# Layer with FFN, LRU and attention mixer, and second FFN

A Trainium2 kernel in Tile, and a series of changes to it. Each change is traced through the code, then its result is given.

The kernel runs one layer over 512 tokens of width 1024: a gated FFN, a mixer with a linear recurrence and attention, and a second gated FFN. Each fp32 operand of a weight product is split into a rounded F32R high part and a low remainder, and `pe` sums high by high, high by low and low by high into PSUM banks. `sync` loads most raw weights into the `raw` slots, `act`, `dve` and `pool` make the high and low parts, and the `Weights` queue keeps this work a few units ahead of the matmuls. Tags with fixed slot counts hold the working tiles: `t2k` in SBUF, `bank` in PSUM, `w` for scratch. Semaphores derived from each tile's reads and writes order the engines.

## The inputs

The reference program's inputs, by name, type and shape:

~~~text
x: float32 [1, 512, 1024]
ffn1_pre_g: float32 [1, 1024]
ffn1_w_gu: float32 [1, 1024, 5632]
ffn1_w_down: float32 [1, 2816, 1024]
ffn1_post_g: float32 [1, 1024]
mix_pre_g: float32 [1, 1024]
w_in: float32 [1, 1024, 1792]
conv_w: float32 [1, 4, 512]
conv_b: float32 [1, 512]
w_rg: float32 [1, 8, 64, 64]
b_rg: float32 [1, 512]
w_ig: float32 [1, 8, 64, 64]
b_ig: float32 [1, 512]
lru_lambda: float32 [1, 512]
sinks: float32 [1, 8]
g_lru_out: float32 [1, 512]
g_attn_out: float32 [1, 512]
w_o: float32 [1, 1024, 1024]
mix_post_g: float32 [1, 1024]
ffn2_pre_g: float32 [1, 1024]
ffn2_w_gu: float32 [1, 1024, 5632]
ffn2_w_down: float32 [1, 2816, 1024]
ffn2_post_g: float32 [1, 1024]
~~~

## The kernel

This version passes the check below. Parts that the changes do not touch are left out, as marked.

~~~python
from contextlib import ExitStack
import concourse.bass as bass
import concourse.tile as tile
from concourse import mybir
from concourse.masks import make_identity
from concourse._compat import with_exitstack
F32 = mybir.dt.float32
F32R = mybir.dt.float32r
U8 = mybir.dt.uint8
AF = mybir.ActivationFunctionType
ALU = mybir.AluOpType
AX = mybir.AxisListType
P = 128
T = 512
NB = T // P
D = 1024
KD = D // P
F = 2816
FC = F // P
C = 512
KC = C // P
HD = 64
EPS = 1e-6
LRU_C = 8.0
MASK_VALUE = -1e30
NT2K = 38
NW = 8
NWS = 6
NRAW = 5
CLASSIC1, CLASSIC2 = 4, 6
PUMPS = [(2, 1)] * 8 + [(2, 0), (1, 0), (4, 0)]
FILLS = {1: 4, 2: 5, 4: 5, 5: 5, 7: 5}
WARM = 6
AHEAD = 4
LATE = 3
BEFORE = 1
ROWS = [
    ("ffn1_post_g", KD), ("mix_pre_g", KD), ("mix_post_g", KD), ("ffn2_pre_g", KD),
    ("conv_w", 4 * KC), ("conv_b", KC), ("b_rg", KC), ("b_ig", KC), ("lru_lambda", KC),
    ("g_lru_out", KC), ("g_attn_out", KC),
]
class Weights:
    def __init__(self):
        self.raws, self.tiles, self.left, self.units = [], {}, [], []
        self.loaded = self.rounded = self.split = self.taken = 0
        self.ready, self.todo, self.owed = {}, [], []
    def raw(self, load):
        self.raws.append(load)
        self.left.append(0)
        return len(self.raws) - 1
    def unit(self, raw, cast, low, pre=None, first=False):
        self.units.append((raw, cast, low, pre, first))
        self.left[raw] += 1
    def load(self, n=1):
        for _ in range(n):
            self.load_one()
    def load_one(self):
# ... lines 58 to 67 left out
    def fill(self, n, early=False):
        while self.split < min(self.taken + n, len(self.units)):
            if self.rounded == self.split:
                self.round()
            if early and self.rounded == self.split + 1 < len(self.units) and self.units[self.rounded][4]:
                self.round()
            raw, _, low, _, _ = self.units[self.split]
            low(self.tiles[raw], *self.ready[self.split])
            self.split += 1
            self.left[raw] -= 1
            if not self.left[raw]:
                if self.owed:
                    self.owed.pop(0)()
                else:
                    self.load()
            if early and self.rounded == self.split:
                self.round()
    def later(self, n, fn, *args):
        self.todo.append((self.taken + n, fn, args))
    def take(self, ahead=AHEAD, early=False):
        self.fill(1 + ahead, early or ahead >= AHEAD)
        self.taken += 1
        todo, self.todo = self.todo, []
        for i, fn, args in todo:
            if i <= self.taken:
                fn(*args)
            else:
                self.todo.append((i, fn, args))
        return self.ready.pop(self.taken - 1)
@with_exitstack
def tile_layer(ctx: ExitStack, tc: tile.TileContext, out: bass.AP, **ins: bass.AP):
    nc = tc.nc
    pe, dve, act, pool, sync = nc.tensor, nc.vector, nc.scalar, nc.gpsimd, nc.sync
    const = ctx.enter_context(tc.tile_pool(name="const", bufs=1))
    big = ctx.enter_context(tc.tile_pool(name="big", bufs=1))
    wpool = ctx.enter_context(tc.tile_pool(name="wpool", bufs=1))
    tmp = ctx.enter_context(tc.tile_pool(name="tmp", bufs=2))
    small = ctx.enter_context(tc.tile_pool(name="small", bufs=4))
    psum = ctx.enter_context(tc.tile_pool(name="psum", bufs=8, space=bass.MemoryType.PSUM))
    hbm = ctx.enter_context(tc.tile_pool(name="hbm", bufs=1, space=bass.MemoryType.DRAM))
    E = mybir.EngineType
    ctx.enter_context(tc.manual_schedule(engines={E.PE, E.DVE, E.Activation, E.Pool, E.SP}))
    ALL = slice(0, T)
    HALF = [slice(0, T // 2), slice(T // 2, T)]
    HALF_D = [slice(0, T), slice(T, D)]
    SIDE = [slice(0, HD), slice(HD, P)]
    def bank(name):
        return psum.tile([P, T], F32, tag="bank", name=name)
    def t2k(name, dt=F32):
        return big.tile([P, T], dt, tag="t2k", name=name, bufs=NT2K)
    spare = []
    def fours(name, dt):
        t = big.tile([P, NB * T], dt, tag="z", name=name, bufs=2)
        return [t[:, i * T:(i + 1) * T] for i in range(NB)]
    def acc_tile(name):
        return tmp.tile([P, T], F32, tag="acc", name=name, bufs=3)
    def r_tile(name):
        return big.tile([P, T], F32, tag="R", name=name)
    def wide(name):
        return big.tile([P, NB * T], F32, tag="z", name=name, bufs=2)
    def wt(name, w=T, dt=F32):
        return tmp.tile([P, w], dt, tag="w", name=name, bufs=NW)
    W = Weights()
    w1, w2, w_in, w_o = ins["ffn1_w_gu"], ins["ffn2_w_gu"], ins["w_in"], ins["w_o"]
    def load_raw(srcs, nk, w, name):
        raw = wpool.tile([P, nk * w], F32, tag="raw", name=f"raw_{name}", bufs=NRAW).rearrange("p (k c) -> p k c", k=nk)
        o = 0
        for src in srcs:
            n = src.shape[1]
            sync.dma_start(raw[:, :, o:o + n], src.rearrange("(k p) c -> p k c", p=P))
            o += n
        return raw
    class Deferred:
        def tensor_sub(self, *args):
            self.args = args
        def run(self):
            dve.tensor_sub(*self.args)
    class Shared:
        parts = slice(0, KD // 2), slice(KD // 2, KD)
        def tensor_sub(self, lo, x, hi):
            for eng, ks in zip((dve, pool), self.parts):
                eng.tensor_sub(lo[:, ks], x[:, ks], hi[:, ks])
    deferred, shared = Deferred(), Shared()
    def w_tiles(nk, c, name):
        return (wpool.tile([P, nk, c], F32R, tag="whi", name=f"whi_{name}", bufs=NWS),
                wpool.tile([P, nk, c], F32R, tag="wlo", name=f"wlo_{name}", bufs=NWS))
    def add_unit(r, part, nk, c, name, low=dve):
        def two(t, like):
            return t.rearrange("p k (i d) -> p k i d", i=2) if len(like.shape) == 4 else t
# ... lines 157 to 161 left out
        def take_low(raw, hi, lo):
            x = part(raw)
            low.tensor_sub(two(lo, x), x, two(hi.bitcast(F32), x))
        W.unit(r, cast, take_low)
    def add_pair(srcs, nk, name, low=(dve, dve)):
        r = W.raw(lambda: load_raw(srcs, nk, 2 * P, name))
        return [lambda j=j: add_unit(r, lambda raw: raw[:, :, j * P:(j + 1) * P], nk, P, f"{name}{j}", low[j]) for j in range(2)]
    def add_cols(src, c, nk, name, r0=0, low=(dve, dve)):
        return add_pair([src[0, r0 * P:(r0 + nk) * P, c * P:(c + 2) * P]], nk, f"{name}{c}_", low)
# ... lines 171 to 182 left out
        def of(block):
            return W.tiles[block[0]][:, :, block[1]]
# ... lines 185 to 190 left out
            def low(raw, hi, lo):
                dve.tensor_sub(lo, of(block), hi.bitcast(F32))
            W.unit(block[0], cast, low, pre)
        def combine(fn, o, x, y):
            return lambda: fn(of(o), of(x), of(y))
# ... lines 196 to 203 left out
        def srcs(half, q):
            r = half * (D // 2) + q * 2 * P
            return [w_gu[0, r:r + 2 * P, o + f * P:o + (f + 4) * P] for o in (0, F)]
        rx, ry = ([W.raw(lambda half=half, q=q: load_raw(srcs(half, q), 2, 8 * P, f"{name}{'xy'[half]}{f}{q}_")) for q in range(2)] for half in range(2))
        gate, up = slice(0, T), slice(T, 2 * T)
        def of(block):
            return W.tiles[block[0]][:, :, block[1]]
# ... lines 211 to 215 left out
            def low(raw, hi, lo):
                dve.tensor_sub(lo, of(block), hi.bitcast(F32))
            W.unit(block[0], cast, low, pre, True)
        def combine(fn, o, x, y):
            def run():
                assert max(o[0], x[0], y[0]) < W.loaded
                fn(of(o), of(x), of(y))
# ... lines 223 to 229 left out
    def add_seven_down(wd, f, name):
        rx, ry = (W.raw(lambda i=i: load_raw([wd[0, (f + k) * P:(f + k + 2) * P, HALF_D[i]] for k in (0, 2)], 2, D, f"{name}{'yx'[i]}d{f}_")) for i in (1, 0))
        first, second = HALF_D
        b11, b21, b12, b22 = (ry, first), (ry, second), (rx, first), (rx, second)
        def of(block):
            return W.tiles[block[0]][:, :, block[1]]
        def unit(block, n, pre=None):
            def cast(raw):
                hi, lo = w_tiles(2, T, f"{name}d{n}{f}_")
                act.copy(hi, of(block))
                return hi, lo
            def low(raw, hi, lo):
                dve.tensor_sub(lo, of(block), hi.bitcast(F32))
            W.unit(block[0], cast, low, pre)
        def combine(fn, o, x, y):
            def run():
                assert max(o[0], x[0], y[0]) < W.loaded
                fn(of(o), of(x), of(y))
# ... lines 248 to 254 left out
        unit(b11, "v")
    for add in add_pair([w1[0, :, o + P:o + 2 * P] for o in (0, F)], KD, "second", (dve, pool)):
        add()
    GROUPS1 = [(0, 4), (4, 8), (8, 12), (12, 16), (16, 22)]
    for g, (f0, f1) in enumerate(GROUPS1):
        if g == 0:
            for f in range(2, f1, 2):
                add_gate_up(w1, f, "a")
            for dh in range(2):
                r = W.raw(lambda dh=dh: load_raw([ins["ffn1_w_down"][0, :f1 * P, HALF_D[dh]]], f1, T, f"ad0{dh}"))
# ... lines 265 to 267 left out
        else:
            add_octo(w1, f0, "a")
            if g > 1:
                add_seven_down(ins["ffn1_w_down"], GROUPS1[g - 1][0], "a")
            if f1 < FC:
                continue
            add_quad(w1, f0 + 4, "a")
        for c in range(0, KD, 2):
            for add in add_cols(ins["ffn1_w_down"], c, f1 - f0, f"ad{g}", f0):
# ... lines 277 to 313 left out
        r = W.raw(lambda: load_raw([ins["ffn2_w_down"][0, f * P:(f + 2) * P, :]], 2, D, f"br{f}"))
        for dh, sl in enumerate(HALF_D):
            def cast(raw, dh=dh, sl=sl):
                hi, lo = w_tiles(2, T, f"br{f}{dh}")
                act.activation(hi, raw[:, :, sl], AF.Copy, scale=-1.0 if dh else 1.0)
                return hi, lo
            def low(raw, hi, lo, dh=dh, sl=sl):
                if dh:
                    dve.scalar_tensor_tensor(lo, raw[:, :, sl], -1.0, hi.bitcast(F32), op0=ALU.mult, op1=ALU.subtract)
                else:
                    dve.tensor_sub(lo, raw[:, :, sl], hi.bitcast(F32))
            W.unit(r, cast, low)
    for f in range(f0, f1, 2):
        add_rows(f)
    def rows_of(name):
        a = ins[name]
        return a[0].rearrange("w (c p) -> (w c) p", p=P) if name == "conv_w" else a[0].rearrange("(c p) -> c p", p=P)
    xn = [[t2k(f"xn{b}{hf}") for hf in range(2)] for b in range(NB)]
    rows_t = t2k("rows")
    g1rows = rows_t[:KD, P:2 * P]
    first_raw = {}
    def load_x(half, hf):
        for b in (2 * half, 2 * half + 1):
            sync.dma_start(xn[b][hf], ins["x"][0, b * P:(b + 1) * P, hf * T:(hf + 1) * T])
    for i in range(2):
        load_x(0, i)
        for o in (0, F):
            r = first_raw[o, i] = t2k(f"first{o}{i}").rearrange("p (k c) -> p k c", k=4)
            sync.dma_start(r, w1[0, i * T:(i + 1) * T, o:o + P].rearrange("(k p) c -> p k c", p=P))
    W.load()
    for i in range(2):
        load_x(1, i)
    n_rows = sum(n for _, n in ROWS)
    rows = rows_t[:n_rows, :P]
    col_of, r0 = {}, 0
    W.load()
    for name, n in ROWS:
        if name in ("b_rg", "b_ig"):
            j = name == "b_ig"
            for i, nm in enumerate(("b_rg", "b_ig")):
                sync.dma_start(rows[r0:r0 + n, SIDE[(i + j) % 2]], rows_of(nm)[:, SIDE[j]])
        else:
            sync.dma_start(rows[r0:r0 + n, :], rows_of(name))
        col_of[name] = (r0, n)
        r0 += n
    sinks = const.tile([P, 8], F32, name="sinks")
    sync.dma_start(sinks, ins["sinks"][0:1, :].to_broadcast([P, 8]))
    ident = const.tile([P, P], F32, name="ident")
    make_identity(nc, ident)
    pool.dma_start(g1rows, rows_of("ffn1_pre_g"))
    def filled(name, w, value):
        t = const.tile([P, w], F32, name=name)
        dve.memset(t, value)
        return t
    ones = const.tile([P, P], F32R, name="ones")
    dve.memset(ones.bitcast(F32), 1.0)
    mean_d = filled("mean_d", 1, 1.0 / D)
    mean_c = filled("mean_c", 1, 1.0 / C)
    eps = filled("eps", 1, EPS)
    eps4 = filled("eps4", 1, 4 * EPS)
    dummy = const.tile([P, 1], F32, name="dummy")
    def preload(func):
        act.activation(dummy, eps, func)
    cols = const.tile([P, n_rows], F32, name="cols")
    half_g = const.tile([P, KD], F32, name="half_g")
    nsink = const.tile([P, 8], F32, name="nsink")
    def colrange(name):
        lo, n = col_of[name]
        return cols[:, lo:lo + n]
    def col(name, i):
        return colrange(name)[:, i:i + 1]
    def make_cols():
        cols_ps = bank("cols_ps")
        pe.transpose(cols_ps[:, :n_rows], rows, ident[:n_rows, :n_rows])
        dve.tensor_copy(cols, cols_ps[:, :n_rows])
        dve.tensor_scalar(half_g, colrange("ffn1_post_g"), 0.5, None, op0=ALU.mult)
        dve.tensor_scalar(nsink, sinks, -1.0, None, op0=ALU.mult)
    def mm3(ps, w, k, x, start, stop):
        (hi, lo), (xh, xl) = w, x
        pe.matmul(ps, hi[:, k, :], xh, start=start, stop=False)
        pe.matmul(ps, hi[:, k, :], xl, start=False, stop=False)
        pe.matmul(ps, lo[:, k, :], xh, start=False, stop=stop)
    def product(w, xs, sl=ALL, name="", hooks=()):
        ps = bank(name)
        hooks = dict(hooks)
# ... lines 399 to 402 left out
        return ps
    def k_high(ws, banks, xs, sl, ks, goes_on=False):
        for k in ks:
            xh = xs[k][0][:, sl]
            for (hi, lo), ps in zip(ws, banks):
                pe.matmul(ps[:, sl], hi[:, k, :], xh, start=k == 0 and not goes_on, stop=False, skip_group_check=True)
                pe.matmul(ps[:, sl], lo[:, k, :], xh, start=False, stop=False, skip_group_check=True)
    def k_low(ws, banks, xs, sl, by_k=False):
        n = len(xs)
        each = [(w, k) for k in range(n) for w in zip(ws, banks)] if by_k else [(w, k) for w in zip(ws, banks) for k in range(n)]
        for ((hi, _), ps), k in each:
            pe.matmul(ps[:, sl], hi[:, k, :], xs[k][1][:, sl], start=False, stop=k == n - 1, skip_group_check=True)
    def square(src, sl, name, scale=1.0):
        sq = wt(f"sq_{name}")[:, sl]
        act.activation(sq, src, AF.Square, scale=scale)
        return sq
    v4 = lambda t: t.rearrange("p (a b) -> p a b", a=NB)
    class InvRms:
        def __init__(self, accs, mean, half, name, eps=eps):
            self.accs, self.mean, self.half, self.name, self.eps = accs, mean, half, name, eps
        def stats(self):
            self.ps = ps = bank(f"rms_{self.name}")
            self.dg = []
            for i in range(2):
                b = 2 * self.half + i
                for j, a in enumerate(self.accs):
                    pe.matmul(ps[:, i:i + 1], a[:, b * P:(b + 1) * P], self.mean, start=j == 0, stop=j == len(self.accs) - 1)
            self.invert(ps[:, :2])
        def invert(self, ms, scale=1.0):
            n = self.name
            rms = small.tile([P, 2], F32, tag="rms", name=f"rms_s{n}")
            act.activation(rms, ms, AF.Sqrt, bias=self.eps, scale=scale)
            rs = small.tile([P, 2], F32, tag="rs", name=f"rs_{n}")
            dve.reciprocal(rs, rms)
            split = self.half == 1
            factors, w = [rs], ones.bitcast(F32)
            if split:
                high = small.tile([P, NB], F32R, tag="rh4", name=f"rh4_{n}", bufs=1)[:, :2]
                low = small.tile([P, NB], F32, tag="rl4", name=f"rl4_{n}", bufs=1)[:, :2]
                dve.tensor_copy(high, rs)
                dve.tensor_sub(low, rs, high.bitcast(F32))
                factors, w = [rs, low], ones
            t = wt(f"dg_{n}", T, F32R if split else F32)
            for sl, r in zip(HALF, factors):
                dve.tensor_tensor(t[:, sl].rearrange("p (a b) -> p a b", a=2), ident.unsqueeze(1).to_broadcast([P, 2, P]),
                                  r.unsqueeze(2).to_broadcast([P, 2, P]), op=ALU.mult)
                self.dg.append((w, t[:, sl]))
        def spread(self):
            o = self.ps[:, T // 2:]
            for i, (w, d) in enumerate(self.dg):
                pe.matmul(o, w, d, start=i == 0, stop=i == len(self.dg) - 1)
            return o
    class InvRmsRows:
        def __init__(self, acc, mean, name):
            self.acc, self.mean, self.name = acc, mean, name
        def stats(self):
            self.ps = ps = bank(f"rms_{self.name}")
            for b in range(NB):
                pe.matmul(ps[:, b:b + 1], self.acc[:, b * P:(b + 1) * P], self.mean, start=True, stop=True)
            self.invert(ps[:, :NB])
        def invert(self, ms, scale=1.0):
            n = self.name
            rms, rs, low = (small.tile([P, NB], F32, tag=t, name=f"{t}_{n}", bufs=1) for t in ("rms4", "rs4", "rl4"))
            high = small.tile([P, NB], F32R, tag="rh4", name=f"rh4_{n}", bufs=1)
# ... lines 467 to 471 left out
            for d, r in zip(self.dg, (rs, low)):
                dve.tensor_tensor(v4(d), ident.unsqueeze(1).to_broadcast([P, NB, P]), r.unsqueeze(2).to_broadcast([P, NB, P]), op=ALU.mult)
        def spread(self):
            for i, d in enumerate(self.dg):
                pe.matmul(self.ps, ones, d, start=i == 0, stop=i == 1)
            return self.ps
    def stream():
        xs = [wpool.tile([P, 4 * T], F32, tag="raw", name=f"xT{i}", bufs=NRAW) for i in range(2)]
        return xs, [x[:, c * T:(c + 1) * T] for x in xs for c in range(4)]
    x_tiles, xT = stream()
    xT_hbm = [hbm.tile([P, 4 * T], F32, name=f"xT_hbm{i}") for i in range(2)]
    def x_parts(name):
        return [(t2k(f"xh_{name}{c}", F32R), t2k(f"xl_{name}{c}", F32R)) for c in range(KD)]
    def x_high(x, src, gain, sl):
        act.activation(x[0][:, sl], src, AF.Copy, scale=gain)
    def x_low(x, src, gain, sl):
        dve.scalar_tensor_tensor(x[1][:, sl], src, gain, x[0].bitcast(F32)[:, sl], op0=ALU.mult, op1=ALU.subtract)
    def dealt(t, s=slice(0, 2)):
        return t.rearrange("p (i b n) -> p b i n", b=NB, n=32)[:, 2 * s.start:2 * s.stop]
    def in_turn(t):
        return t.rearrange("p (b i n) -> p b i n", i=NB, n=32)
    def sides(t):
        t = t.rearrange("p (i s m) -> p s i m", s=2, m=64)
        return t[:, 0], t[:, 1]
    class Next:
        def __init__(self, name, pre=None, gain=None):
# ... lines 498 to 501 left out
            self.acc = tmp.tile([P, T], F32, tag="acc", name=f"acc_n{name}", bufs=3)
            self.rms = InvRmsRows(self.acc, mean_d, f"n{name}")
            self.R = None
        def high(self, c, h):
            x_high(self.xs[c], xT[c][:, HALF[h]], col(self.pre, c), HALF[h])
        def low(self, c, sl):
            x_low(self.xs[c], xT[c][:, sl], col(self.pre, c), sl)
        def sum_squares(self):
            for c in range(KD):
                if c == 0:
                    act.activation(self.acc, xT[c], AF.Square)
                else:
                    dve.tensor_add(self.acc, self.acc, square(xT[c], ALL, f"n{self.name}{c}"))
        def stats(self):
            self.rms.stats()
        def spread(self):
            if self.R is None:
                self.R = big.tile([P, T], F32, tag="R", name=f"R_{self.name}")
                act.copy(self.R, self.rms.spread())
        def sums(self, k):
            n = f"{self.name}{k}"
            xa, xb, t13, t24 = (wt(f"{s}_{n}") for s in ("xa", "xb", "ta", "tb"))
            b11 = t2k(f"b11_{n}", F32R)
            highs = [t2k(f"{s}h_{n}", F32R) for s in ("b2", "t13", "t24")]
            for x, c in ((xa, k), (xb, k + 4)):
                dve.scalar_tensor_tensor(x, xT[c], self.gain(c), self.R, op0=ALU.mult, op1=ALU.mult)
            (al, ar), (bl, br), (t1, t3), (t2, t4) = (sides(x) for x in (xa, xb, t13, t24))
            act.copy(in_turn(b11[:, HALF[0]]), dealt(xa, slice(0, 1)))
            dve.tensor_sub(t1, ar, al)
            dve.tensor_sub(t3, br, ar)
            dve.tensor_sub(t2, br, t1)
            dve.tensor_sub(t4, bl, t2)
            for h, x in zip(highs, (xb, t13, t24)):
                act.copy(in_turn(h), dealt(x))
            self.made = n, xa, b11, highs, (xb, t13, t24)
        def lows(self, k):
            n, xa, b11, highs, xs = self.made
            l, r = HALF
            dve.tensor_sub(in_turn(b11[:, r]), dealt(xa, slice(0, 1)), in_turn(b11.bitcast(F32)[:, l]))
            self.t["b11", k] = b11[:, l], b11[:, r]
            for s, h, x, names in zip(("b2", "t13", "t24"), highs, xs, (("b21", "b22"), ("t1", "t3"), ("t2", "t4"))):
                lo = t2k(f"{s}l_{n}", F32R)
                dve.tensor_sub(in_turn(lo), dealt(x), in_turn(h.bitcast(F32)))
                for i, m in enumerate(names):
                    self.t[m, k] = h[:, HALF[i]], lo[:, HALF[i]]
    class Residual:
        def __init__(self, name, gain):
            self.name, self.gain, self.two = name, gain, False
            self.ys = [None] * KD
            self.acc, self.acc2 = (tmp.tile([P, T], F32, tag="acc", name=f"acc{i}_{name}", bufs=3) for i in "ab")
            self.rms = [InvRms([self.acc2], mean_d, h, f"{name}{h}") for h in range(2)]
        def chunk(self, c, ps, part=None, eng=pool, first=None):
            if part is not None:
                (dve.tensor_sub if c >= KD // 2 else dve.tensor_add)(part, ps, part)
# ... lines 556 to 563 left out
            else:
                eng.tensor_add(acc, acc, square(part, ALL, f"{self.name}{c}"))
        def late(self, c, ps, part, h):
            sl = HALF[h]
            if part is not None:
# ... lines 569 to 574 left out
        def late_square(self, c, h):
            self.sq = square(self.ys[c][:, HALF[h]], HALF[h], f"{self.name}{c}{h}")
        def late_add(self, h, first):
            sl = HALF[h]
            if first and not self.two:
# ... lines 580 to 584 left out
        def scale(self, c, h, bc):
            y = self.ys[c][:, HALF[h]]
            dve.scalar_tensor_tensor(y, y, self.gain(c), bc, op0=ALU.mult, op1=ALU.mult)
        def add(self, c, h):
            sl = HALF[h]
            (pool if c % 2 else dve).tensor_add(xT[c][:, sl], self.ys[c][:, sl], xT[c][:, sl])
    def boundary(res, late, xs, parts, nxt, name):
        for i, (c, w) in enumerate(late):
# ... lines 593 to 596 left out
            W.fill((2, 3, 3)[i])
        def steps(ks, h, bc):
            for k in ks:
                res.scale(k, h, bc)
# ... lines 601 to 604 left out
        bcs = [None, None]
        def spread(h):
            bcs[h] = res.rms[h].spread()
        def spread_a():
            spread(0)
            steps((0, 1), 0, bcs[0])
# ... lines 611 to 662 left out
    def like(t, x):
        return t.rearrange("p (a b) -> p a b", a=x.shape[1]) if len(x.shape) == 3 else t
# ... lines 665 to 668 left out
    class Hidden:
        def __init__(self, name, nxt):
            self.name, self.nxt, self.hs, self.g, self.u = name, nxt, {}, {}, {}
            self.in_blocks = False
# ... lines 673 to 676 left out
        def up(self, f, pu):
            us = self.u[f] = self.held[f] if f in self.held else wt(f"us{self.name}{f}")
            dve.tensor_mul(us, pu, self.nxt.R)
        def both(self, f, eng):
            eng.tensor_mul(self.u[f], self.u[f], self.g.pop(f))
# ... lines 682 to 701 left out
        def form(self, name, x):
            self.high(name, x)
            self.low(name)
        def seven_left(self, f, x, second):
            self.blocks[second, 0] = x
            self.form("a12" if second else "a11", x)
# ... lines 708 to 721 left out
            def last_sum():
                dve.scalar_tensor_tensor(s4, s2, -1.0, a12, op0=ALU.mult, op1=ALU.subtract)
                self.high("s4", s4)
            self.steps = [lambda: self.low("s2"), last_sum, lambda: self.low("s4"), lambda: self.low("a22"), lambda: self.low("s1")]
        def quad(self, f, last, ahead, beside=lambda i: None):
            n = f"{self.name}{f}"
            l, r = HALF
            hs = [(t2k(f"hh{n}{j}", F32R), t2k(f"hl{n}{j}", F32R)) for j in range(2)]
            def seven(b, form, first, ahead=AHEAD):
                hi, lo = W.take(ahead)
                for j in range(2):
# ... lines 733 to 738 left out
                def own(t):
                    return dealt(t, slice(h, h + 1))
# ... lines 741 to 745 left out
            def last_half():
                dve.tensor_mul(g1, g1, u4)
            A, D, B = (bank(f"{s}{n}") for s in "adb")
# ... lines 749 to 782 left out
        def octo(self, f, beside, soon=False):
            n = f"{self.name}{f}"
            def did(i):
                for fn in beside.get(i, ()):
                    fn()
            h_hbm = hbm.tile([4 * P, T], F32, name=f"h_{n}")
            def seven(b, form, first, i):
                for q in range(2):
                    hi, lo = W.take(3 if soon and i == 6 and q else AHEAD)
# ... lines 792 to 798 left out
            def each(fn, *args):
                for xs in zip(*args):
                    fn(*xs)
# ... lines 802 to 809 left out
            def pair(make, name):
                return [make(f"{name}{n}{tb}") for tb in range(2)]
# ... lines 812 to 843 left out
        def seven_forms_of(self, f, h_hbm, at=(1, 2.5, 3.5, 4.5, 5.5, 6), dealt_halves=False):
# ... lines 845 to 863 left out
            def begin():
                self.forms, self.blocks = {}, {}
                self.seven_left(f, x[0, 0], 0)
            first, second = ([lambda: self.seven_right(f, x[0, 1], 0)], [lambda: self.seven_left(f, x[1, 0], 1)]), [lambda: self.seven_right(f, x[1, 1], 1)]
            step = [lambda: self.steps.pop(0)()]
            return dict(zip(at, ([fetch], [begin], first[0], first[1], second, step, step)))
        def fetched(self, f, h_hbm, new=t2k):
            for c in range(f, f + 4):
                x = new(f"hx{self.name}{c}")
                sync.dma_start(x, h_hbm[(c - f) * P:(c - f + 1) * P])
                self.u[c] = x
        def classic(self, n, banks, extra, ahead=AHEAD, held={}):
# ... lines 876 to 885 left out
            for f in range(2, n):
                pg = product(W.take(ahead, bool(held)), xs, name=f"pg{self.name}{f}", hooks={4: nxt.stats} if f == 2 and nxt.R is None else {})
                if f == 2:
                    nxt.spread()
                    beside(1)
                    for i in range(2):
# ... lines 892 to 910 left out
        def last_chunks(self, f, h_hbm, extra):
            self.fetched(f, h_hbm)
            todo = list(range(f, f + 4))
            self.quad(f + 4, True, AHEAD, beside=lambda i: (extra.get(i, lambda: None)(), self.split(todo.pop(0)) if 1 < i < 6 else None))
            return [self.hs.pop(c) for c in range(f, f + 6)]
    def seven_down(hid, f, one, part, forms, ahead, beside={}, keep=False, hold=False):
        free = [r_tile] + 3 * [acc_tile]
        for fn in beside.get(-1, ()):
            fn()
        A, B, Dd, E_ = ([bank(f"y{s}{hid.name}{f}{i}") for i in range(2)] for s in "abde")
        for n, (banks, form, blocks) in enumerate(((A, "a11", []), (Dd, "s3", [(1, 1)]), (B, "a12", [(0, 0)]), (A, "s2", [(1, 0)]),
                                    (E_, "s4", [(0, 1)]), (Dd, "a22", [(1, 0)]), (A, "s1", [(1, 1), (0, 1)]))):
            if form == "s3":
                W.fill(AHEAD, True)
                hid.steps.pop(0)()
            one(banks, W.take(ahead if form == "a11" else AHEAD), forms[form], form in ("a11", "s3", "s4"))
            if form == "a11":
                for i in range(2):
                    act.copy(B[i], A[i])
            if hid.steps and form != "s3":
                hid.steps.pop(0)()
            for i in range(2 if form in (("s3", "s2") if keep else ("a12", "s3", "s2", "s4") + (() if hold else ("a22", "s1"))) else 0):
                if keep:
                    o = part(*blocks[0], i)
                    dve.tensor_add(o, o, banks[i])
                    continue
                st = (wt if form == "s1" else free.pop() if free else t2k)("stage")
                act.copy(st, banks[i])
                for half, dh in blocks:
                    o = part(half, dh, i)
                    pool.dma_start(o, st, accum_op=ALU.add)
            for fn in beside.get(n, ()):
                fn()
        return {(0, 0): B, (1, 0): Dd, (0, 1): E_, (1, 1): A}
    n1 = Next("a", gain=lambda c: g1[:, c:c + 1])
    ssx = const.tile([P, 2 * NB], F32, name="ssx")
    g1 = const.tile([P, KD], F32, name="g1")
    def turn_early():
        tp = [bank(f"xtp{c}0") for c in (0, 2)]
        for i in range(2):
            for cc in range(4):
                j = cc % 2
                pe.transpose(tp[cc // 2][:, (2 * j + i) * P:(2 * j + i + 1) * P], xn[i][0][:, cc * P:(cc + 1) * P], ident)
        return dict(zip((0, 2), tp))
    def turn(h, c):
        tp = bank(f"xtp{c}{h}")
        for j in range(2):
            for i in range(2):
                cc = c + j
                pe.transpose(tp[:, (2 * j + i) * P:(2 * j + i + 1) * P], xn[2 * h + i][cc // 4][:, (cc % 4) * P:(cc % 4 + 1) * P], ident)
        return tp
    def turned_high(h, c, tp, eng=act):
        for j in range(2):
            x, g = n1.xs[c + j], g1[:, c + j:c + j + 1]
            if eng is act:
                x_high(x, tp[:, HALF[j]], g, HALF[h])
            else:
                dve.tensor_scalar(x[0][:, HALF[h]], tp[:, HALF[j]], g, None, op0=ALU.mult)
    def turned_low(h, c, tp):
        for j in range(2):
            x_low(n1.xs[c + j], tp[:, HALF[j]], g1[:, c + j:c + j + 1], HALF[h])
    def turned_copy(h, c, tp):
        for j in range(2):
            dve.tensor_copy(xT[c + j][:, HALF[h]], tp[:, HALF[j]])
    ws = [w_tiles(KD, P, f"first{i}") for i in range(2)]
    def piece(j, i):
        (hi, lo), sl = ws[j], slice(4 * i, 4 * i + 4)
        return hi[:, sl, :], lo[:, sl, :], first_raw[(0, F)[j], i]
    def first_hi(j, i):
        hi, lo, raw = piece(j, i)
        act.copy(hi, raw)
    def first_lo(j, i, eng=dve):
        hi, lo, raw = piece(j, i)
        eng.tensor_sub(lo, raw, hi.bitcast(F32))
    class InvRmsX(InvRmsRows):
        def early(self):
            ss = small.tile([P, NB], F32, tag="ss", name=f"ss_{self.name}", bufs=1)
            sx = ssx.rearrange("p (b h) -> p b h", h=2)
            dve.tensor_add(ss, sx[:, :, 0], sx[:, :, 1])
            self.invert(ss, 1.0 / D)
        def stats(self):
            self.ps = bank(f"rms_{self.name}")
    n1.rms = InvRmsX(None, None, "x")
    warm = bank("warm")
    def spin(n):
        for i in range(n):
            pe.matmul(warm[:, (i % 4) * P:(i % 4 + 1) * P], ident, ident, start=True, stop=True)
    spin(WARM)
    g1_ps = bank("g1_ps")
    tps = turn_early()
    pe.transpose(g1_ps[:, :KD], g1rows, ident[:KD, :KD])
    dve.tensor_copy(g1, g1_ps[:, :KD])
    spin(6)
    banks = [bank(f"a_first{i}") for i in range(4)]
    def passes(js, ks, part=0, xpart=0, stop=False):
        for j in js:
            for k in ks:
                pe.matmul(banks[j][:, HALF[0]], ws[j][part][:, k, :], n1.xs[k][xpart][:, HALF[0]],
                          start=k == 0 and part == xpart, stop=stop and k == KD - 1)
    first_hi(0, 0)
    turned_high(0, 0, tps[0])
    turned_high(0, 2, tps[2])
    first_lo(0, 0)
    first_hi(1, 0)
    turned_low(0, 0, tps[0])
    turned_low(0, 2, tps[2])
    first_lo(1, 0)
    lower, upper = range(4), range(4, KD)
    passes((0,), lower)
    tps |= {c: turn(0, c) for c in (4, 6)}
    passes((0,), lower, 1)
    first_hi(0, 1)
    turned_high(0, 4, tps[4])
    first_hi(1, 1)
    turned_high(0, 6, tps[6], dve)
    first_lo(0, 1)
    first_lo(1, 1, pool)
    for c in (4, 6):
        turned_low(0, c, tps[c])
    passes((1,), lower)
    passes((0, 1), lower, 0, 1)
    passes((1,), lower, 1)
    passes((0, 1), upper)
    passes((0, 1), upper, 1)
    passes((0, 1), upper, 0, 1, True)
    ws += [W.take(0) for _ in range(2)]
    for c in range(0, KD, 2):
        turned_copy(0, c, tps[c])
    passes((2, 3), range(KD))
    passes((2, 3), range(KD), 1)
    passes((2, 3), range(KD), 0, 1, True)
    for b in range(NB):
        for hf in range(2):
            act.activation(wt(f"xsq{b}{hf}"), xn[b][hf], AF.Square, accum_out=ssx[:, 2 * b + hf:2 * b + hf + 1])
    n1.rms.early()
    tps = {c: turn(1, c) for c in range(0, KD, 2)}
    for c in range(0, KD, 2):
        turned_high(1, c, tps[c])
    for c in range(0, KD, 2):
        turned_low(1, c, tps[c])
    for c in range(0, KD, 2):
        turned_copy(1, c, tps[c])
    W.fill(2)
    k_high(ws, banks, n1.xs, HALF[1], range(6))
    n1.stats()
    n1.spread()
    preload(AF.Silu)
    n1.sums(0)
    k_high(ws, banks, n1.xs, HALF[1], range(6, 8))
    k_low(ws, banks, n1.xs, HALF[1])
    n1.lows(0)
    n1.sums(1)
    n1.lows(1)
    make_cols()
    def decay_factor():
        lam = colrange("lru_lambda")
        def s4(name):
            return const.tile([P, KC], F32, name=name)
        nabs = s4("nabs")
        dve.tensor_scalar(nabs, lam, -1.0, None, op0=ALU.mult)
        dve.tensor_tensor(nabs, nabs, lam, op=ALU.min)
        z = s4("z")
        act.activation(z, nabs, AF.Exp)
        s = s4("s")
        dve.tensor_scalar(s, z, 2.0, None, op0=ALU.add)
        dve.reciprocal(s, s)
        dve.tensor_mul(s, s, z)
        s2 = s4("s2")
        dve.tensor_mul(s2, s, s)
        q = s4("q")
        dve.tensor_scalar(q, s2, 1.0 / 15, None, op0=ALU.mult)
        for n in (13, 11, 9, 7, 5, 3):
            dve.scalar_tensor_tensor(q, q, 1.0 / n, s2, op0=ALU.add, op1=ALU.mult)
        dve.scalar_tensor_tensor(q, q, 1.0, s, op0=ALU.add, op1=ALU.mult)
# ... lines 1085 to 1093 left out
    def load_gates():
        t = t2k("gates_raw").rearrange("p (a b) -> p a b", a=KC)
        for i, nm in enumerate(("w_rg", "w_ig")):
            src = ins[nm][0].rearrange("(c j) i o -> j i c o", j=2)
            for j in range(2):
                sync.dma_start(t[SIDE[j], :, SIDE[(i + j) % 2]], src[j])
        gw["both"] = t
    def split_gates():
        tiles = fours("gates", F32R)
        for nm, w in gw.items():
            hi, lo = (tiles.pop().rearrange("p (a b) -> p a b", a=KC) for _ in range(2))
            act.copy(hi, w)
            pool.tensor_sub(lo, w, hi.bitcast(F32))
            gw[nm] = hi, lo
    def masks():
# ... lines 1109 to 1116 left out
        return neg
    hid = Hidden("a", n1)
    def by_token_blocks(o, h, w, k, blk, start, stop):
        (hh, hl_), (hi, lo) = h, w
        for j, (x, a) in enumerate(((hh, hi), (hh, lo), (hl_, hi))):
            pe.matmul(o, x[:, blk], a[:, k, :], start=start and j == 0, stop=stop and j == 2, skip_group_check=True)
    def by_dealt_tokens(banks, w, h, first):
        for i in range(2):
            for k in range(2):
                by_token_blocks(banks[i], h, w, k, slice((2 * i + k) * P, (2 * i + k + 1) * P), first and k == 0, k == 1)
    rows_hbm = {(tb, dh): hbm.tile([P, T], F32, name=f"yr_a{tb}{dh}") for tb in range(NB) for dh in range(2)}
    row_sums = {}
    def read_rows(dh):
        if dh:
            t = wpool.tile([P, NB * T], F32, tag="raw", name="rows_a1", bufs=NRAW)
# ... lines 1132 to 1134 left out
        for tb in range(NB):
            sync.dma_start(row_sums[dh][tb], rows_hbm[tb, dh])
    moves = {}
    def turn_sums(dh):
        z = wpool.tile([P, NB * T], F32, tag="raw", name="zy1", bufs=NRAW) if dh else wide("zy0")
# ... lines 1140 to 1145 left out
    def move_sums(dh):
# ... lines 1147 to 1149 left out
        for i in range(4):
            for q in range(4):
                (pool if q % 2 else sync).dma_start(chunks[32 * q:32 * (q + 1), :, i * P:(i + 1) * P], turned[32 * i:32 * (i + 1), :, q])
        for c in range(4):
            parts[4 * dh + c] = chunks[:, c]
    def first_down(hs):
        for dh in range(2):
            ybanks = [bank(f"ya0{dh}{tb}") for tb in range(NB)]
            for f in range(len(hs)):
# ... lines 1159 to 1162 left out
                if (dh, f) in ((0, 1), (0, 2), (0, 3), (1, 0)):
                    n = 4 * dh + f
                    (n1.sums if n in (1, 3) else n1.lows)(2 if n < 3 else 3)
                    if n == 3:
                        lend(x_tiles)
# ... lines 1168 to 1172 left out
    def lend(tiles):
        for x, h in zip(tiles, xT_hbm):
            pool.dma_start(h, x)
# ... lines 1176 to 1225 left out
    def in_product(name, hooks=(), ahead=AHEAD):
        return product(W.take(ahead), mx.xs, name=name, hooks=hooks)
    def scaled(t, b):
        dve.tensor_mul(t, b, R)
        return t
# ... lines 1231 to 1274 left out
    R = mx.R
    xps = [conv_in(ci, b) for ci, b in enumerate(xl_banks)]
    k0, q0 = home[0][:, :P], home[0][:, P:P + T]
    def in_parts(b, first, name, low=dve):
        dve.tensor_mul(first, b[:, :P], R[:, :P])
        x = scaled(wt(name), b)
# ... lines 1281 to 1310 left out
    def later(i, fn, *args):
        todo.append((i, fn, args))
# ... lines 1313 to 1317 left out
    def turned_gate(ci, b):
        Gs[ci] = scaled(t2k(f"G{ci}"), b)
    def gelu(ci):
        act.activation(Gs[ci], Gs[ci], AF.Gelu_apprx_tanh)
# ... lines 1322 to 1333 left out
    def pump(n):
        for _ in range(n):
            next(steps, None)
# ... lines 1337 to 1343 left out
    def decay_b(ci):
        dve.scalar_tensor_tensor(th[ci], squares[ci], 1.0, th[ci], op0=ALU.add, op1=ALU.mult)
    def root(ci):
        act.activation(th[ci], th[ci], AF.Sqrt)
    def root_u(ci):
        dve.tensor_mul(us_[ci], us_[ci], th[ci])
    hl = us_
    def scan(ci):
        dve.tensor_tensor_scan(hl[ci], rs_[ci], us_[ci], initial=0.0, op0=ALU.mult, op1=ALU.add)
    scale = HD ** -0.5
    yns = []
    ssq = const.tile([P, NB], F32, name="ssq")
# ... lines 1356 to 1376 left out
    def scores(b, n):
        if n == 0:
            products(b)
        mx_ = small.tile([P, 4], F32, tag="mx", name=f"mx{b}{n}")
# ... lines 1381 to 1394 left out
        if n == 0:
            unit[b, "nm"] = small.tile([P, 8], F32, tag="nm", name=f"nm{b}")
        nm = unit[b, "nm"]
        dve.scalar_tensor_tensor(nm[:, own], mx_, -scale, nsink[:, own], op0=ALU.mult, op1=ALU.min)
        if n:
            unit[b, "es"] = small.tile([P, 8], F32, tag="es", name=f"es{b}")
# ... lines 1401 to 1425 left out
    def values(b, n):
# ... lines 1427 to 1429 left out
        def rows(b):
            return v[:, (2 * b + n) * (HD + 1):(2 * b + n + 1) * (HD + 1)]
# ... lines 1432 to 1437 left out
        rden = small.tile([P, 4], F32, tag="rden", name=f"rden{b}{n}")
# ... lines 1439 to 1452 left out
    rat = const.tile([P, NB], F32, name="rat")
    def root_rms(bs):
        act.activation(rat[:, bs], ssq[:, bs], AF.Sqrt, bias=eps, scale=1.0 / C)
    def invert_rms(bs):
        dve.reciprocal(rat[:, bs], rat[:, bs])
# ... lines 1458 to 1515 left out
    def turn_rows(b, ci):
        pe.transpose(tps[ci][:, b * P:(b + 1) * P], yns[b][:, ci * P:(ci + 1) * P], ident)
# ... lines 1518 to 1528 left out
    def gated(ci):
        dve.tensor_mul(hl[ci], hl[ci], Gs[ci])
    def low_rows(ci):
        x_low(ysp[ci + KC], tps[ci], col("g_attn_out", ci), ALL)
# ... lines 1533 to 1540 left out
    accl = tmp.tile([P, T], F32, tag="acc", name="acc_lru", bufs=3)
# ... lines 1542 to 1552 left out
    EARLY = KD - LATE
    def wo_attn(cs, between=lambda: None):
        ks = range(KC, KD)
        for k in ks:
# ... lines 1557 to 1605 left out
    x_hbm = hbm.tile([T, D], F32, name="x_hbm")
# ... lines 1607 to 1612 left out
    parts = {(tb, dh): hbm.tile([P, T], F32, name=f"yp_b{tb}{dh}") for tb in range(NB) for dh in range(2)}
    def by_tokens(banks, w, h, first):
        (hi, lo), (hh, hl_) = w, h
        for i in range(2):
# ... lines 1617 to 1642 left out
    def read_x(i):
        x = wpool.tile([P, 2 * D], F32, tag="raw", name=f"x_rows{i}", bufs=NRAW)
# ... lines 1645 to 1690 left out
    def place(tb, i):
        dh, c0, c1 = pieces[tb][i]
        return kept[tb // 2, dh][tb % 2][:, c0:c1] if i < 2 else final[:, :c1 - c0]
# ... lines 1694 to 1700 left out
    for tb in range(NB):
        end = tb == NB - 1
        last = []
        ss = small.tile([P, 3], F32, tag="ss3", name=f"ss_b{tb}")
        tot = small.tile([P, 1], F32, tag="tot", name=f"tot_b{tb}")
        for i, (dh, c0, c1) in enumerate(pieces[tb]):
# ... lines 1707 to 1709 left out
            if i == 2:
                ss_last = small.tile([P, 1], F32, tag="tot", name="ss_last")
# ... lines 1712 to 1719 left out
        rs = small.tile([P, 1], F32, tag="rs1", name=f"rs_b{tb}")
# ... lines 1721 to 1732 left out
_INS = [
# ... lines 1734 to 1737 left out
def kernel(**inputs):
# ... lines 1739 to 1745 left out
    for name in _INS:
        a = _np.ascontiguousarray(inputs[name])
        arrays[f"in_{name}"] = a
        args[name] = nc.dram_tensor(f"in_{name}", a.shape, _mybir.dt.from_np(a.dtype), kind="ExternalInput").ap()
    out = nc.dram_tensor("out_dram", (1, T, D), F32, kind="ExternalOutput").ap()
# ... lines 1751 to 1755 left out
~~~

## The check

Each version is built for the chip and then run in the instruction-level simulator with its race detector on. The run must end, and the outputs must be finite and agree with the reference within bounds. A version can fail by a data race (a PSUM bank conflict among them), a semaphore race, a deadlock, NaN or inf, wrong values, a read of memory that it has not written, or a refusal by the build. The simulator fills memory that was never written with NaN and refuses most reads of bytes that still belong to an earlier tile. Tile gives a tile its slot at its first write; tiles of one tag take their slots in the order in which the code first writes them, while other ready work may be reordered; a deadlock over slots is found when the kernel is built.

## Change 1, to the kernel above

~~~diff
--- before.py
+++ after.py
@@ -30,7 +30,7 @@
 CLASSIC1, CLASSIC2 = 4, 6
 PUMPS = [(2, 1)] * 8 + [(2, 0), (1, 0), (4, 0)]
 FILLS = {1: 4, 2: 5, 4: 5, 5: 5, 7: 5}
-WARM = 6
+WARM = 7
 AHEAD = 4
 LATE = 3
 BEFORE = 1
@@ -335,14 +335,18 @@
     def load_x(half, hf):
         for b in (2 * half, 2 * half + 1):
             sync.dma_start(xn[b][hf], ins["x"][0, b * P:(b + 1) * P, hf * T:(hf + 1) * T])
-    for i in range(2):
-        load_x(0, i)
-        for o in (0, F):
-            r = first_raw[o, i] = t2k(f"first{o}{i}").rearrange("p (k c) -> p k c", k=4)
-            sync.dma_start(r, w1[0, i * T:(i + 1) * T, o:o + P].rearrange("(k p) c -> p k c", p=P))
-    W.load()
+    def load_first(o, i):
+        r = first_raw[o, i] = t2k(f"first{o}{i}").rearrange("p (k c) -> p k c", k=4)
+        sync.dma_start(r, w1[0, i * T:(i + 1) * T, o:o + P].rearrange("(k p) c -> p k c", p=P))
+    load_x(0, 0)
+    sync.dma_start(g1rows, rows_of("ffn1_pre_g"))
+    load_first(0, 0)
+    load_x(0, 1)
+    for o, i in ((F, 0), (0, 1), (F, 1)):
+        load_first(o, i)
     for i in range(2):
         load_x(1, i)
+    W.load()
     n_rows = sum(n for _, n in ROWS)
     rows = rows_t[:n_rows, :P]
     col_of, r0 = {}, 0
@@ -358,15 +362,14 @@
         r0 += n
     sinks = const.tile([P, 8], F32, name="sinks")
     sync.dma_start(sinks, ins["sinks"][0:1, :].to_broadcast([P, 8]))
+    ones = const.tile([P, P], F32R, name="ones")
+    dve.memset(ones.bitcast(F32), 1.0)
     ident = const.tile([P, P], F32, name="ident")
     make_identity(nc, ident)
-    pool.dma_start(g1rows, rows_of("ffn1_pre_g"))
     def filled(name, w, value):
         t = const.tile([P, w], F32, name=name)
         dve.memset(t, value)
         return t
-    ones = const.tile([P, P], F32R, name="ones")
-    dve.memset(ones.bitcast(F32), 1.0)
     mean_d = filled("mean_d", 1, 1.0 / D)
     mean_c = filled("mean_c", 1, 1.0 / C)
     eps = filled("eps", 1, EPS)
@@ -971,7 +974,8 @@
             x_low(n1.xs[c + j], tp[:, HALF[j]], g1[:, c + j:c + j + 1], HALF[h])
     def turned_copy(h, c, tp):
         for j in range(2):
-            dve.tensor_copy(xT[c + j][:, HALF[h]], tp[:, HALF[j]])
+            o, x = xT[c + j][:, HALF[h]], tp[:, HALF[j]]
+            (dve.tensor_copy if h else act.copy)(o, x)
     ws = [w_tiles(KD, P, f"first{i}") for i in range(2)]
     def piece(j, i):
         (hi, lo), sl = ws[j], slice(4 * i, 4 * i + 4)
@@ -994,70 +998,74 @@
     warm = bank("warm")
     def spin(n):
         for i in range(n):
-            pe.matmul(warm[:, (i % 4) * P:(i % 4 + 1) * P], ident, ident, start=True, stop=True)
+            pe.matmul(warm[:, (i % 4) * P:(i % 4 + 1) * P], ones.bitcast(F32), ones.bitcast(F32), start=True, stop=True)
     spin(WARM)
     g1_ps = bank("g1_ps")
     tps = turn_early()
     pe.transpose(g1_ps[:, :KD], g1rows, ident[:KD, :KD])
     dve.tensor_copy(g1, g1_ps[:, :KD])
-    spin(6)
+    spin(4)
     banks = [bank(f"a_first{i}") for i in range(4)]
-    def passes(js, ks, part=0, xpart=0, stop=False):
+    def passes(js, ks, part=0, xpart=0, stop=False, sl=HALF[0]):
         for j in js:
             for k in ks:
-                pe.matmul(banks[j][:, HALF[0]], ws[j][part][:, k, :], n1.xs[k][xpart][:, HALF[0]],
+                pe.matmul(banks[j][:, sl], ws[j][part][:, k, :], n1.xs[k][xpart][:, sl],
                           start=k == 0 and part == xpart, stop=stop and k == KD - 1)
+    def rest(js, sl, between=lambda: None):
+        for k in range(KD):
+            passes(js, (k,), sl=sl)
+        passes(js, range(KD), 1, 0, sl=sl)
+        between()
+        passes(js, range(KD), 0, 1, True, sl=sl)
     first_hi(0, 0)
     turned_high(0, 0, tps[0])
     turned_high(0, 2, tps[2])
     first_lo(0, 0)
-    first_hi(1, 0)
     turned_low(0, 0, tps[0])
     turned_low(0, 2, tps[2])
-    first_lo(1, 0)
     lower, upper = range(4), range(4, KD)
     passes((0,), lower)
     tps |= {c: turn(0, c) for c in (4, 6)}
     passes((0,), lower, 1)
+    passes((0,), lower, 0, 1)
+    first_hi(1, 0)
+    turned_high(0, 4, tps[4])
+    first_lo(1, 0)
+    turned_high(0, 6, tps[6], dve)
     first_hi(0, 1)
-    turned_high(0, 4, tps[4])
     first_hi(1, 1)
-    turned_high(0, 6, tps[6], dve)
     first_lo(0, 1)
     first_lo(1, 1, pool)
     for c in (4, 6):
         turned_low(0, c, tps[c])
     passes((1,), lower)
-    passes((0, 1), lower, 0, 1)
+    passes((1,), lower, 0, 1)
     passes((1,), lower, 1)
     passes((0, 1), upper)
     passes((0, 1), upper, 1)
     passes((0, 1), upper, 0, 1, True)
+    for c in range(0, KD, 2):
+        turned_copy(0, c, tps[c])
+    tps = {c: turn(1, c) for c in range(0, KD, 2)}
+    for c in range(0, KD, 2):
+        turned_high(1, c, tps[c], dve if c == 4 else act)
+    for c in range(0, KD, 2):
+        turned_low(1, c, tps[c])
+    rest((0, 1), HALF[1])
     ws += [W.take(0) for _ in range(2)]
     for c in range(0, KD, 2):
-        turned_copy(0, c, tps[c])
-    passes((2, 3), range(KD))
-    passes((2, 3), range(KD), 1)
-    passes((2, 3), range(KD), 0, 1, True)
+        turned_copy(1, c, tps[c])
     for b in range(NB):
         for hf in range(2):
             act.activation(wt(f"xsq{b}{hf}"), xn[b][hf], AF.Square, accum_out=ssx[:, 2 * b + hf:2 * b + hf + 1])
     n1.rms.early()
-    tps = {c: turn(1, c) for c in range(0, KD, 2)}
-    for c in range(0, KD, 2):
-        turned_high(1, c, tps[c])
-    for c in range(0, KD, 2):
-        turned_low(1, c, tps[c])
-    for c in range(0, KD, 2):
-        turned_copy(1, c, tps[c])
     W.fill(2)
-    k_high(ws, banks, n1.xs, HALF[1], range(6))
-    n1.stats()
-    n1.spread()
-    preload(AF.Silu)
-    n1.sums(0)
-    k_high(ws, banks, n1.xs, HALF[1], range(6, 8))
-    k_low(ws, banks, n1.xs, HALF[1])
+    def between():
+        n1.stats()
+        n1.spread()
+        preload(AF.Silu)
+        n1.sums(0)
+    rest((2, 3), ALL, between)
     n1.lows(0)
     n1.sums(1)
     n1.lows(1)
~~~

The change reorders the opening loads, sends `g1rows` through `sync`, spins on `ones`, and finishes `banks[0]` and `banks[1]` through `rest` before `banks[2]` and `banks[3]` begin. Two things are to be checked: whether the starts on `HALF[1]` leave the finished `HALF[0]` sums intact, and whether the `turn(1, c)` banks get slots from releases that wait on no later `pe` instruction.

Each of `banks[0]` and `banks[1]` takes 24 matmuls on `HALF[0]`: 8 high by high, 8 with `part` 1, 8 with `xpart` 1. The added `passes((0,), lower, 0, 1)` is matched by narrowing the later call to `(1,)`, so no term repeats. Only then does `rest((0, 1), HALF[1])` start at `k == 0` in the same banks. The Trainium skill, "PSUM — Partial Sum Buffer", states that a start clears the bank's written bits and not its data, and that PSUM writes land in issue order. The remaining `passes` calls target banks 2 and 3, so the finished sums stay.

In first-write order `warm`, two early `xtp` banks, `g1_ps`, `banks[0]`, two more `xtp` banks and `banks[1]` fill the 8 slots. `warm` ends at `spin(4)`, `g1_ps` at `dve.tensor_copy(g1, g1_ps[:, :KD])`, and the four `xtp` banks at `turned_low(0, c, tps[c])` and the `act.copy` in `turned_copy(0, c, tps[c])`. All six endings precede `turn(1, c)` in the code, and what they wait on (loads, the memset of `ones`, earlier transposes, and `act` and `dve` work coded before them) needs no later `pe` instruction. Four slots serve the turns, two serve `banks[2]` and `banks[3]`.

Verdict: it passes the check.

Result: the version passed the check.

## Change 2, to the kernel above

This one passes the check and is taken as given; a later change starts from it.

~~~diff
--- before.py
+++ after.py
@@ -30,7 +30,7 @@
 CLASSIC1, CLASSIC2 = 4, 6
 PUMPS = [(2, 1)] * 8 + [(2, 0), (1, 0), (4, 0)]
 FILLS = {1: 4, 2: 5, 4: 5, 5: 5, 7: 5}
-WARM = 6
+WARM = 7
 AHEAD = 4
 LATE = 3
 BEFORE = 1
@@ -971,7 +971,8 @@
             x_low(n1.xs[c + j], tp[:, HALF[j]], g1[:, c + j:c + j + 1], HALF[h])
     def turned_copy(h, c, tp):
         for j in range(2):
-            dve.tensor_copy(xT[c + j][:, HALF[h]], tp[:, HALF[j]])
+            o, x = xT[c + j][:, HALF[h]], tp[:, HALF[j]]
+            (dve.tensor_copy if h else act.copy)(o, x)
     ws = [w_tiles(KD, P, f"first{i}") for i in range(2)]
     def piece(j, i):
         (hi, lo), sl = ws[j], slice(4 * i, 4 * i + 4)
@@ -994,35 +995,42 @@
     warm = bank("warm")
     def spin(n):
         for i in range(n):
-            pe.matmul(warm[:, (i % 4) * P:(i % 4 + 1) * P], ident, ident, start=True, stop=True)
+            pe.matmul(warm[:, (i % 4) * P:(i % 4 + 1) * P], ones.bitcast(F32), ones.bitcast(F32), start=True, stop=True)
     spin(WARM)
     g1_ps = bank("g1_ps")
     tps = turn_early()
     pe.transpose(g1_ps[:, :KD], g1rows, ident[:KD, :KD])
     dve.tensor_copy(g1, g1_ps[:, :KD])
-    spin(6)
+    spin(4)
     banks = [bank(f"a_first{i}") for i in range(4)]
-    def passes(js, ks, part=0, xpart=0, stop=False):
+    def passes(js, ks, part=0, xpart=0, stop=False, sl=HALF[0]):
         for j in js:
             for k in ks:
-                pe.matmul(banks[j][:, HALF[0]], ws[j][part][:, k, :], n1.xs[k][xpart][:, HALF[0]],
+                pe.matmul(banks[j][:, sl], ws[j][part][:, k, :], n1.xs[k][xpart][:, sl],
                           start=k == 0 and part == xpart, stop=stop and k == KD - 1)
+    def rest(js, sl, between=lambda: None):
+        for k in range(KD):
+            passes(js, (k,), sl=sl)
+        passes(js, range(KD), 1, 0, sl=sl)
+        between()
+        passes(js, range(KD), 0, 1, True, sl=sl)
     first_hi(0, 0)
     turned_high(0, 0, tps[0])
     turned_high(0, 2, tps[2])
     first_lo(0, 0)
-    first_hi(1, 0)
     turned_low(0, 0, tps[0])
     turned_low(0, 2, tps[2])
-    first_lo(1, 0)
     lower, upper = range(4), range(4, KD)
     passes((0,), lower)
     tps |= {c: turn(0, c) for c in (4, 6)}
     passes((0,), lower, 1)
+    passes((0,), lower, 0, 1)
+    first_hi(1, 0)
+    turned_high(0, 4, tps[4])
+    first_lo(1, 0)
+    turned_high(0, 6, tps[6], dve)
     first_hi(0, 1)
-    turned_high(0, 4, tps[4])
     first_hi(1, 1)
-    turned_high(0, 6, tps[6], dve)
     first_lo(0, 1)
     first_lo(1, 1, pool)
     for c in (4, 6):
~~~

## Change 3, to the kernel above

~~~diff
--- before.py
+++ after.py
@@ -358,15 +358,14 @@
         r0 += n
     sinks = const.tile([P, 8], F32, name="sinks")
     sync.dma_start(sinks, ins["sinks"][0:1, :].to_broadcast([P, 8]))
+    ones = const.tile([P, P], F32R, name="ones")
+    dve.memset(ones.bitcast(F32), 1.0)
     ident = const.tile([P, P], F32, name="ident")
     make_identity(nc, ident)
-    pool.dma_start(g1rows, rows_of("ffn1_pre_g"))
     def filled(name, w, value):
         t = const.tile([P, w], F32, name=name)
         dve.memset(t, value)
         return t
-    ones = const.tile([P, P], F32R, name="ones")
-    dve.memset(ones.bitcast(F32), 1.0)
     mean_d = filled("mean_d", 1, 1.0 / D)
     mean_c = filled("mean_c", 1, 1.0 / C)
     eps = filled("eps", 1, EPS)
~~~

The change moves the creation and memset of `ones` ahead of `ident` and deletes `pool.dma_start(g1rows, rows_of("ffn1_pre_g"))`. Two things are to be checked: whether the bytes of `g1rows` are written before `pe.transpose` reads them into `g1_ps`, and whether `ones` is written before every matmul that reads it.

`g1rows` is `rows_t[:KD, P:2 * P]`: partitions 0 to 7, columns 128 to 255. The deleted `pool.dma_start` is the line that filled it. The `sync` loop over `ROWS` fills `rows`, which is `rows_t[:n_rows, :P]`; the counts sum to 72 rows, all in columns 0 to 127. Those DMAs give `rows_t` its slot but leave the 8 by 128 block of `g1rows` untouched. With `xn` (8 tiles), the `first` tiles (4) and `rows_t`, only 13 of 38 `t2k` slots are in use, so that slot is fresh and the block still holds the fill, NaN.

`ones` is set by `dve.memset(ones.bitcast(F32), 1.0)`, now before `ident`. Its matmul readers, such as `spread`, are coded later and depend on that memset, so this place holds.

`pe.transpose(g1_ps[:, :KD], g1rows, ident[:KD, :KD])` still runs, with no write of those columns to wait for. Its 8 NaN rows become all 128 by 8 elements of `g1_ps[:, :KD]`, the gains meant for `g1`. A chip would take leftover bytes as gains there.

Verdict: it produces NaN or inf.

Result: the version produced NaN or inf.

~~~text
NonfiniteError: g1_ps_175 has 1024 nan elements, 100%
~~~

## Change 4, on top of change 2

This one passes the check and is taken as given; later changes start from it.

~~~diff
--- before.py
+++ after.py
@@ -23,14 +23,14 @@
 EPS = 1e-6
 LRU_C = 8.0
 MASK_VALUE = -1e30
-NT2K = 38
+NT2K = 37
 NW = 8
 NWS = 6
 NRAW = 5
 CLASSIC1, CLASSIC2 = 4, 6
 PUMPS = [(2, 1)] * 8 + [(2, 0), (1, 0), (4, 0)]
 FILLS = {1: 4, 2: 5, 4: 5, 5: 5, 7: 5}
-WARM = 7
+WARM = 6
 AHEAD = 4
 LATE = 3
 BEFORE = 1
@@ -971,8 +971,7 @@
             x_low(n1.xs[c + j], tp[:, HALF[j]], g1[:, c + j:c + j + 1], HALF[h])
     def turned_copy(h, c, tp):
         for j in range(2):
-            o, x = xT[c + j][:, HALF[h]], tp[:, HALF[j]]
-            (dve.tensor_copy if h else act.copy)(o, x)
+            dve.tensor_copy(xT[c + j][:, HALF[h]], tp[:, HALF[j]])
     ws = [w_tiles(KD, P, f"first{i}") for i in range(2)]
     def piece(j, i):
         (hi, lo), sl = ws[j], slice(4 * i, 4 * i + 4)
@@ -995,7 +994,7 @@
     warm = bank("warm")
     def spin(n):
         for i in range(n):
-            pe.matmul(warm[:, (i % 4) * P:(i % 4 + 1) * P], ones.bitcast(F32), ones.bitcast(F32), start=True, stop=True)
+            pe.matmul(warm[:, (i % 4) * P:(i % 4 + 1) * P], ident, ident, start=True, stop=True)
     spin(WARM)
     g1_ps = bank("g1_ps")
     tps = turn_early()
@@ -1018,19 +1017,18 @@
     turned_high(0, 0, tps[0])
     turned_high(0, 2, tps[2])
     first_lo(0, 0)
+    first_hi(1, 0)
     turned_low(0, 0, tps[0])
     turned_low(0, 2, tps[2])
+    first_lo(1, 0)
     lower, upper = range(4), range(4, KD)
     passes((0,), lower)
     tps |= {c: turn(0, c) for c in (4, 6)}
     passes((0,), lower, 1)
-    passes((0,), lower, 0, 1)
-    first_hi(1, 0)
+    first_hi(0, 1)
     turned_high(0, 4, tps[4])
-    first_lo(1, 0)
+    first_hi(1, 1)
     turned_high(0, 6, tps[6], dve)
-    first_hi(0, 1)
-    first_hi(1, 1)
     first_lo(0, 1)
     first_lo(1, 1, pool)
     for c in (4, 6):
~~~

## Change 5, on top of change 4

~~~diff
--- before.py
+++ after.py
@@ -23,7 +23,7 @@
 EPS = 1e-6
 LRU_C = 8.0
 MASK_VALUE = -1e30
-NT2K = 37
+NT2K = 38
 NW = 8
 NWS = 6
 NRAW = 5
@@ -1017,10 +1017,8 @@
     turned_high(0, 0, tps[0])
     turned_high(0, 2, tps[2])
     first_lo(0, 0)
-    first_hi(1, 0)
     turned_low(0, 0, tps[0])
     turned_low(0, 2, tps[2])
-    first_lo(1, 0)
     lower, upper = range(4), range(4, KD)
     passes((0,), lower)
     tps |= {c: turn(0, c) for c in (4, 6)}
~~~

The change raises `NT2K` from 37 to 38 and removes the calls `first_hi(1, 0)` and `first_lo(1, 0)`. Two things are to be checked: whether `ws[1]`, high and low, is written over `lower` before `passes` reads it, and whether the slot of `first_raw[F, 0]` is released in time for the `t2k` tiles that follow.

`piece(j, i)` selects blocks `4 * i` to `4 * i + 3` of `ws[j]`, so `first_hi(1, 0)` and `first_lo(1, 0)` wrote blocks 0 to 3 of `ws[1]`. The calls that remain for `j` 1 are `first_hi(1, 1)` and `first_lo(1, 1, pool)`, which write blocks 4 to 7 only. Both `ws` pairs take their `whi` and `wlo` slots first, out of `NWS = 6`, so no earlier tile left data there. `passes((1,), lower)` uses `part=0` and reads `ws[1][0][:, k, :]` for `k` from 0 to 3. At `k` 0 the matmul reads high weights that were never written.

The low half has the same hole, but `passes((1,), lower, 1)` comes later in `pe` order, so the high read is met first.

`first_raw[F, 0]` loses its two readers and keeps only its DMA, and a slot's release depends on its accessors, so it frees sooner; `NT2K` also rises by one. The slots hold. The gate half's partner product in `banks[1]` does not: a chip would multiply leftover SBUF bytes into it.

Verdict: it reads memory that it has not written, or goes out of bounds.

Result: the version read memory that it had not written, or went out of bounds.

~~~text
RuntimeError: Attempt to read data for sbuf tensor whi_first1_167 (id: 54) accessed memory that's uninitialized
~~~
